# Transformer block: retention, latent attention and MLP with seven-product matmuls

A Trainium2 kernel in Tile, and a series of changes to it. Each change is traced through the code, then its result is given.

The kernel computes a block on 256 tokens; most fp32 operands are split into an F32R `hi` and `lo`, and TensorE sums three products of them in PSUM. Large products run through `stream`, which for each part n after part 0 loads weights through part n+6, prepares them through part n+4, issues the matmuls of part n and then the entries of `later` that are due. In `product`, a `Seven` step does seven block products in four parts from token combinations made by `combine`; an `Eight` step does eight in two parts, and `partial` with `done` joins the PSUM banks at the end of each half. Weights pass through the rings `raw` (5 slots), `hi` and `lo` (4 each) and extra pairs of a room; 16 KiB activations share the six slots of `act16`, and PSUM is split into four `mm` and four `at` banks. Inside `manual_schedule` the engines keep code order, and waits between engines are generated from the tiles' reads and writes.

## The inputs

The reference program's inputs, by name, type and shape:

~~~text
x: float32 [1, 256, 2048]
positions: int32 [1, 256]
norm_mix_g: float32 [1, 2048]
w_in: float32 [1, 2048, 11328]
ret_norm_g: float32 [1, 2048]
w_ret_o: float32 [1, 2048, 2048]
q_a_norm_g: float32 [1, 512]
w_q_b: float32 [1, 512, 3072]
kv_a_norm_g: float32 [1, 512]
w_kv_b: float32 [1, 512, 4096]
w_mla_o: float32 [1, 2048, 2048]
w_out: float32 [1, 2048, 2048]
norm_mlp_g: float32 [1, 2048]
w_up: float32 [1, 2048, 8192]
w_down: float32 [1, 8192, 2048]
norm_f_g: float32 [2048]
~~~

## The kernel

This version passes the check below. Parts that the changes do not touch are left out, as marked.

~~~python
import math
from contextlib import ExitStack
import numpy as np
import concourse.bass as bass
import concourse.bacc as bacc
import concourse.tile as tile
from concourse import mybir
from concourse._compat import with_exitstack
from concourse.bass_utils import run_bass_kernel_spmd
F32 = mybir.dt.float32
F32R = mybir.dt.float32r
BF16 = mybir.dt.bfloat16
I32 = mybir.dt.int32
AF = mybir.ActivationFunctionType
ALU = mybir.AluOpType
P = 128
S = 256
D = 2048
KT = D // P
LORA = 512
LT = LORA // P
RH = 8
MH = 16
CHUNK = 64
DFF = 8192
FT = DFF // P
SU = 3
SJ = KT // 2
ST = SU * 1024 // P
EARLY, LATE = 3, 2
AHEAD = 4
PAIRED = 6
MAKE = 7, 2 * EARLY + 18
SUMS = (4, 7, 10), (0, 1, 2)
MANUAL = {getattr(mybir.EngineType, n) for n in ('Activation', 'DVE', 'PE', 'SP', 'Pool')}
SSF = 68
DP = FT // 2
KP = KT // 2
SEVEN = {"rv": ((2, 4, 5), (1, 3, 5)), "gr": ((3, 5), (1, 3, 5)), "yr": ((1, 3, 5), (1, 3, 5)), "gm": ((3, 5, 6), (1, 3, 5))}
DS = (4, 7, 9, 12, 14, 17, 19, 22, 24, 27), (3, 5, 7, 9, 11, 13, 15, 17, 19, 21, 24, 27)
KEPT = 3
MORE = 3
EPS = 1e-6
QK_SCALE = float(192.0 ** -0.5)
LOWEST = -3.4e38
WARM = 8
MASKED = -3.0e38
MAGIC = 12582912.0
INV_2PI = float(np.float32(1.0 / (2.0 * math.pi)))
C1 = 6.25
C2 = 17.0 / 512.0
C3 = float(np.float32(2.0 * math.pi - C1 - C2))
PI_F = 3.1415925
V_MIX, V_RET, V_QA, V_KV, V_MLP, V_INV = 0, 16, 32, 36, 40, 56
N_VEC = 60
LEAD = S + 3 * P
LEAD_TILES = (0, 6, 12)
LEAD_CHUNKS = (0, 1, 2, 4, 6, 8, 10, 12, 14, 16)
C_ID, C_MASK = 0, 128
N_CONST = 512
# ... lines 61 to 68 left out
def _rope_cols():
# ... lines 70 to 73 left out
    c[:, 0] = np.tile(inv64, 2)
    c[:, 1] = np.tile(inv32, 4)
# ... lines 76 to 90 left out
def block_kernel(ctx: ExitStack, tc: tile.TileContext, A):
    nc = tc.nc
    V, SC, G, PE = nc.vector, nc.scalar, nc.gpsimd, nc.tensor
    act = ctx.enter_context(tc.tile_pool(name="act", bufs=6))
    wp = ctx.enter_context(tc.tile_pool(name="wp", bufs=3))
    cp = ctx.enter_context(tc.tile_pool(name="cp", bufs=1))
    pmm = ctx.enter_context(tc.tile_pool(name="pmm", bufs=4, space=bass.MemoryType.PSUM))
    pat = ctx.enter_context(tc.tile_pool(name="pat", bufs=4, space=bass.MemoryType.PSUM))
    def big(name, dt=F32, shape=(P, KT, S)):
        return act.tile(list(shape), dt, tag="act16", name=name)
    class Pair:
        def __init__(self, name):
            self.t = [big(f"{name}{i}", F32R, (P, KT // 2, 2, S)) for i in range(2)]
        def both(self, k):
            return self.t[k // 8][:, k % 8].rearrange("p j n -> p (j n)")
        def hi(self, k, sl=slice(None)):
            return self.t[k // 8][:, k % 8, 0, sl]
        def lo(self, k, sl=slice(None)):
            return self.t[k // 8][:, k % 8, 1, sl]
        def span(self, k, n):
            b = self.t[k // 8][:, k % 8 : k % 8 + n]
            return b[:, :, 0], b[:, :, 1]
    class Lora:
        def __init__(self, t):
            self.t = t
        def both(self, k):
            return self.t[:, k].rearrange("p j n -> p (j n)")
        def hi(self, k, sl=slice(None)):
            return self.t[:, k, 0, sl]
        def lo(self, k, sl=slice(None)):
            return self.t[:, k, 1, sl]
    def mmps(name):
        return pmm.tile([P, 512], F32, tag="mm", name=name)
    def atps(name):
        return pat.tile([P, 512], F32, tag="at", name=name)
    uid = [0]
    def wtile(kind, shape):
        uid[0] += 1
        dt, bufs = (F32, 5) if kind == "raw" else (F32R, 4)
        return wp.tile(shape, dt, tag=kind, bufs=bufs, name=f"{kind}{uid[0]}")
    def weights(src, shape, into=None):
        raw = wtile("raw", shape)
        hi, lo = into or (wtile(kind, shape) for kind in ("hi", "lo"))
        load = nc.sync.dma_start(raw, src)
        if uid[0] < 40:
            tc.keep_in_program_order(load)
        SC.copy(hi, raw)
        V.tensor_tensor(out=lo, in0=raw, in1=hi.bitcast(F32), op=ALU.subtract)
        return hi, lo
    HK = KT // 2
    def t_pass1(out, w, x, k0, n, start):
        for k in range(n):
            PE.matmul(out, w[0][:, k], x.both(k0 + k), start=start and k == 0, stop=False)
    def t_pass2(out, w, x, k0, n, stop):
        for k in range(n):
            PE.matmul(out[:, :S], w[1][:, k], x.hi(k0 + k), start=False, stop=stop and k == n - 1)
    def t_half(out, src, x, half):
        w = weights(src[:, half * HK : (half + 1) * HK], [P, HK, P])
        t_pass1(out, w, x, half * HK, HK, half == 0)
        t_pass2(out, w, x, half * HK, HK, half == 1)
# ... lines 151 to 156 left out
    def lora_pair(src, x):
        hi, lo = weights(src, [P, 2, LT, P])
        ps = mmps(f"lt{uid[0]}")
        for i in range(2):
# ... lines 161 to 164 left out
            for k in range(LT):
                PE.matmul(out, lo[:, i, k], x.hi(k), start=False, stop=k == LT - 1)
            yield i, out
    def n_unit(outs, src, x, k0, nk, start, stop):
        for kh in range(0, nk, 2):
            w = weights(src[:, kh : kh + 2], [P, 2, 512])
            first, last = start and kh == 0, stop and kh == nk - 2
            for t, out in enumerate(outs):
                n_tile(out, w, x, t, k0 + kh, 2, first, last)
    def n_tile(out, w, x, t, k0, nk, start, stop):
        ts = slice(t * P, (t + 1) * P)
        for k in range(nk):
            PE.matmul(out, x.hi(k0 + k, ts), w[0][:, k], start=start and k == 0, stop=False)
            PE.matmul(out, x.lo(k0 + k, ts), w[0][:, k], start=False, stop=False)
        for k in range(nk):
            PE.matmul(out, x.hi(k0 + k, ts), w[1][:, k], start=False, stop=stop and k == nk - 1)
    PRODUCTS = ((3, 0, 0), (4, 0, 1), (2, 1, 0), (5, 1, 1), (6, 2, 0), (1, 2, 1), (7, 3, 0))
    def combine(pair, j, o):
        n = o.shape[1]
        x, q = wtile("raw", [P, n, 2, 2, P]), wtile("raw", [P, n, 4, P])
        hi, lo = pair.span(2 * j, 2 * n)
        V.tensor_tensor(
            out=x.rearrange("p j k t n -> p (j k) (t n)"), in0=hi.bitcast(F32), in1=lo.bitcast(F32), op=ALU.add
        )
        a11, a12, a21, a22 = (x[:, :, k, t] for t in range(2) for k in range(2))
        a2, a5, a6, a4 = (q[:, :, f] for f in range(4))
        yield
        V.tensor_tensor(out=a2, in0=a11, in1=a12, op=ALU.subtract)
        V.tensor_tensor(out=a5, in0=a11, in1=a21, op=ALU.subtract)
        yield
        V.tensor_tensor(out=a6, in0=a2, in1=a21, op=ALU.subtract)
        V.tensor_tensor(out=a4, in0=a6, in1=a22, op=ALU.add)
        yield
        split(o[:, :, 0], o[:, :, 1], q)
    class Combos:
        FORM = {2: 0, 5: 1, 6: 2, 4: 3}
        RAW = {1: (1, 0), 3: (0, 1), 7: (1, 1)}
        def __init__(self, name, pair):
            self.name, self.pair, self.t = name, pair, []
        def make(self, c):
            if c % 2 == 0:
                self.t.append(big(f"{self.name}{c // 2}", F32R, (P, KT // 4, 2, 4, P)))
            return combine(self.pair, 2 * c, self.t[-1][:, c % 2 * 2 : c % 2 * 2 + 2])
        def get(self, f, j):
            if f in self.RAW:
                k, t = self.RAW[f]
                ts = slice(t * P, (t + 1) * P)
                return self.pair.hi(2 * j + k, ts), self.pair.lo(2 * j + k, ts)
            o = self.t[j // 4][:, j % 4]
            return o[:, 0, self.FORM[f]], o[:, 1, self.FORM[f]]
    slot = [0]
    env = {}
    def rings(pool, more, sraw, forms, big=None):
        slot[0] = -1
        env.update(pool=pool, more=more, sraw=sraw, forms=forms, big=big)
    def pair(shape):
        pool, more = env["pool"], env["more"]
        slot[0] += 1
        if slot[0] % (4 + more) < 4:
            return [wtile(kind, shape) for kind in ("hi", "lo")]
        if env["big"]:
            t = env["big"][:, slot[0] % (4 + more) - 4]
            n = math.prod(shape[1:])
            return [t[:, i, :n].rearrange("p (a b) -> p a b", a=shape[1]) for i in range(2)]
        return [
            pool.tile(shape, F32R, tag=f"more{kind}", bufs=more, name=f"more{kind}{uid[0]}_{slot[0]}")
            for kind in ("hi", "lo")
        ]
    class Step:
        def __init__(self, qs, src, x, j, between, end):
            self.qs, self.src, self.x, self.j, self.between, self.end = qs, src, x, j, between, end
            self.ws = {}
        def load(self, part):
# ... lines 238 to 240 left out
            if env["sraw"]:
                self.ra = env["pool"].tile([P, 2, 512], F32, tag="sraw", bufs=2, name=f"sraw{uid[0]}")
            else:
                self.ra = wtile("raw", [P, 2, 512])
            nc.sync.dma_start(self.ra, self.src[:, :2])
            nc.sync.dma_start(self.rb, self.src[:, 2:])
            forms = env["forms"]
            self.fa, self.fb = (forms[:, (2 * self.j + i) % forms.shape[1]] for i in range(2))
        def prep(self, part):
            if part == 0:
# ... lines 251 to 261 left out
        def middle(self):
            pass
        def mm(self, part):
            if part == 0 and self.j == 0:
                self.qs.update({f: (mmps if f in (3, 4, 2, 5) else atps)(f"zs{uid[0]}{f}") for f in (3, 4, 2, 5, 6, 1, 7)})
            if part == 1:
                self.between()
            hi, lo = self.ws.pop(part)
            first, last = self.j == 0, self.j == SJ - 1
            for f, i, o in PRODUCTS:
                if i == part:
                    ah, al = self.x.get(f, self.j)
                    q = self.qs[f]
                    PE.matmul(q, ah, hi[:, o], start=first, stop=False)
                    PE.matmul(q, al, hi[:, o], start=False, stop=False)
                    PE.matmul(q, ah, lo[:, o], start=False, stop=last)
            if part == 3 and last:
                self.end()
    ROLE = {(0, 0): 0, (0, 1): 1, (1, 0): 4, (1, 1): 7}
# ... lines 281 to 299 left out
        def __init__(self, pair, j, sets):
            self.pair, self.j, self.sets = pair, j, sets
        def load(self):
            pass
        mix = prep = cut = load
        def block(self, k, t):
            ts = slice(t * P, (t + 1) * P)
            return self.pair.hi(2 * self.j + k, ts), self.pair.lo(2 * self.j + k, ts)
# ... lines 308 to 312 left out
    class Eight:
        def __init__(self, banks, src, h, into=None):
            self.banks, self.src, self.h, self.into, self.raw, self.ws = banks, src, h, into, {}, {}
        def load(self, part):
# ... lines 317 to 331 left out
        def add(self, part, t, c):
            hi, lo = self.ws[part]
            i = c if part else 1 - c
            self.banks.add(ROLE[t, c], self.h.block(part, t), (hi[:, i], lo[:, i]))
        def mm(self, part):
# ... lines 337 to 340 left out
            self.after(part)
        def after(self, part):
            pass
    class Seven(Step):
        def __init__(self, banks, src, h, n, end=None):
            super().__init__(None, src, None, n, None, end)
            self.banks, self.h = banks, h
        def load(self, part):
            if part == 0:
                self.h.load()
            super().load(part)
# ... lines 352 to 356 left out
        def middle(self):
            self.h.cut()
        def mm(self, part):
            hi, lo = self.ws.pop(part)
            for f, i, o in PRODUCTS:
                if i == part:
                    self.banks.add(f, self.h.get(f), (hi[:, o], lo[:, o]))
            if part == 3 and self.end:
                self.end()
    def partial(banks, tmp):
        q = banks.q
        def tt(o, a, b, op):
            V.tensor_tensor(out=o, in0=a, in1=b, op=op)
        t3, e, f, q5 = (tmp[:, i] for i in range(4))
        banks.rest = {(0, 0): q5, (0, 1): e, (1, 0): f, (1, 1): t3}
        SC.copy(t3, q[3])
        tt(e, q[6], t3, ALU.add)
        SC.copy(q5, q[5])
        tt(f, q[2], e, ALU.subtract)
        yield
        tt(e, e, q5, ALU.subtract)
        tt(q5, q5, f, ALU.add)
        yield
    later = []
    def soon(n):
        for entry in list(later):
            entry[0] -= 1
            if entry[0] < 0:
                later.remove(entry)
                entry[1]()
    def stream(parts, after):
        loaded = prepped = 0
        for n, (it, h) in enumerate(parts):
            ahead = AHEAD if n else 2
            while loaded < min(len(parts), n + ahead + 3):
                parts[loaded][0].load(parts[loaded][1])
                loaded += 1
            while prepped < min(len(parts), n + ahead + 1):
                parts[prepped][0].prep(parts[prepped][1])
                prepped += 1
            it.mm(h)
            after(n)
            soon(n)
    def product(parts, name, src, x, sets, tmp, at, done, order):
        count = sum(isinstance(p, Seven) for p, h in parts if h == 0)
        for half in range(2):
            banks = Banks(name, half, KP, len(at[half]))
            def end(banks=banks, half=half):
                sums = partial(banks, tmp)
                late = max(at[half]) > KP - 3
                later.extend([d if late else 2 * d + 1, lambda: next(sums)] for d in range(2))
            def last(part, banks=banks, half=half):
                if part:
                    for t in range(2):
                        for c in range(2):
                            later.append([2 * t + c, lambda t=t, c=c: done(banks, t, c, 2 * half + c)])
            s = list(range(sets.shape[1]))[: len(at[half])]
            n = [j for j in order if j not in s]
            for m in range(KP):
                if m in at[half]:
                    j = s.pop(0)
                    st = Seven(banks, src[half, j], Tokens(x, j, sets), count, end if m == max(at[half]) else None)
                    parts += [(st, h) for h in range(4)]
                    count += 1
                else:
                    j = n.pop(0)
                    st = Eight(banks, src[half, j], Tokens(x, j, sets))
                    parts += [(st, h) for h in range(2)]
            st.after = last
        return parts
    def s_end(qs, out, tmp):
        t3, e, f, q5 = (tmp[:, i] for i in range(4))
        c11, c12, c21, c22 = (out[:, t, c] for t in range(2) for c in range(2))
        def tt(eng, o, a, b, op=ALU.add):
            eng.tensor_tensor(out=o, in0=a, in1=b, op=op)
# ... lines 432 to 438 left out
        tt(V, c11, q5, f)
        yield
        tt(V, e, e, q5, ALU.subtract)
        yield
        tt(V, c12, c12, e)
        yield
        tt(V, c22, c22, t3)
        yield
    def join(out, ps):
        t = rope_pool.tile([P, S], F32, tag="join", bufs=2, name="join")
        SC.copy(t, ps[:, S:])
        V.tensor_tensor(out=out, in0=ps[:, :S], in1=t, op=ALU.add)
    def joined(ps):
        t = rope_pool.tile([P, S], F32, tag="val", bufs=2, name="val")
        join(t, ps)
        return t
    def split(hi, lo, val, scale=None):
        if scale is None:
            SC.copy(hi, val)
            V.tensor_tensor(out=lo, in0=val, in1=hi.bitcast(F32), op=ALU.subtract)
        else:
            SC.activation(hi, val, AF.Copy, scale=scale)
            V.scalar_tensor_tensor(
                lo, in0=val, scalar=scale, in1=hi.bitcast(F32), op0=ALU.mult, op1=ALU.subtract
            )
    ones = cp.tile([P, P], F32, name="ones")
    G.memset(ones, 1.0)
    negh = cp.tile([P, 2], F32, name="negh")
    G.memset(negh, -0.5)
    halfpi = cp.tile([P, 1], F32, name="halfpi")
    G.memset(halfpi, math.pi / 2.0)
    warm = cp.tile([P, 1], F32, name="warm")
    SC.activation(warm, halfpi, AF.Copy)
    rctx = ExitStack()
    rope_pool = rctx.enter_context(tc.tile_pool(name="rope", bufs=2))
    cold = rope_pool.tile([P, 512], BF16, tag="cold", bufs=1, name="cold")
# ... lines 475 to 479 left out
    xcp = xctx.enter_context(tc.tile_pool(name="xcp", bufs=1))
    xc = xcp.tile([P, 3, 2, 4, P], F32R, name="xc")
    ictx = ExitStack()
    ip = ictx.enter_context(tc.tile_pool(name="ip", bufs=1))
# ... lines 484 to 488 left out
    lead = [act.tile([P, 4096], F32, tag="act16", name=f"lead{i}") for i in range(3)]
    vec0 = lead[0][:, :N_VEC]
    x = Pair("x")
    posi = ip.tile([P, S], I32, name="posi")
    firsts = [mmps(f"first{j}") for j in range(3)]
    def lead_at(k):
        i = sum(k >= b for b in LEAD_TILES[1:])
        return lead[i], (N_VEC if i == 0 else 0) + (k - LEAD_TILES[i]) * LEAD
    def lead_x(k):
        t, o = lead_at(k)
        return t[:, o : o + S]
# ... lines 500 to 518 left out
    vec = cp.tile([P, N_VEC], F32, name="vec")
    tc.keep_in_program_order(G.tensor_copy(vec, vec0))
    posf = ip.tile([P, S], F32, name="posf")
    angs = []
    def angles(j):
        ang = ip.tile([P, S], F32, name=f"ang{j}")
        V.tensor_scalar(ang, posf, vec[:, V_INV + j : V_INV + j + 1], None, op0=ALU.mult)
        kk = ip.tile([P, S], F32, name=f"kk{j}")
# ... lines 527 to 534 left out
    early = ip.tile([P, 6, S], F32, name="early")
    for j in range(3):
        join(early[:, j], firsts[j])
    con = cp.tile([P, N_CONST], F32, name="con")
# ... lines 539 to 541 left out
    def rms(out, ss, n, width):
        V.tensor_scalar(out, ss, 1.0 / n, EPS, op0=ALU.mult, op1=ALU.add)
        G.tensor_tensor(out=out, in0=out, in1=negh[:, :width], op=ALU.pow)
# ... lines 545 to 551 left out
    xn = ip.tile([P, 2, D], F32, name="xn")
    ssx = ip.tile([P, 2], F32, name="ssx")
    def load_x(t):
        tc.keep_in_program_order(nc.sync.dma_start(xn[:, t], A["x"][t * P : (t + 1) * P]))
        SC.activation(xn[:, t], xn[:, t], AF.Square, accum_out=ssx[:, t : t + 1])
# ... lines 557 to 565 left out
    rx = cp.tile([P, 2], F32, name="rx")
    rms(rx, ssx, D, 2)
    rr = ip.tile([P, 2, P], F32, name="rr")
# ... lines 569 to 573 left out
    rxb = rope_pool.tile([P, S], F32, tag="rxb", bufs=1, name="rxb")
    V.tensor_copy(rxb, pb[:, :S])
    tabs = []
    def table(j):
        ang, kk = angs[j]
        sgn = vec[:, V_INV + 2 + j : V_INV + 3 + j]
        cos, sin = (
            (ip if j == 0 else rope_pool).tile([P, S], F32, tag=f"{name}{j}", bufs=1, name=f"{name}{j}")
# ... lines 582 to 591 left out
    def rope(out, ps, cos, sin, step):
        tmp = rope_pool.tile([P, S], F32, tag="rope", name="rope")
        for d in range(0, P, step):
            s = d + step if (d // step) % 2 == 0 else d - step
            V.tensor_tensor(
                out=tmp[d : d + step], in0=ps[s : s + step], in1=sin[s : s + step], op=ALU.mult
            )
        V.tensor_tensor(out=out, in0=ps, in1=cos, op=ALU.mult)
        V.tensor_tensor(out=out, in0=out, in1=tmp, op=ALU.add)
    qk = big("qk", shape=(P, 2, RH, S))
    for u in range(6, 2 * RH):
        if u in (8, 10):
            for _ in combine(x, u - 8, xc[:, u - 8 : u - 6 if u == 8 else 3]):
                pass
        ps = mmps(f"qk{u}")
        t_unit(ps, A["w_rqk"][u], x)
        if u < 12:
            rope(qk[:, u % 2, u // 2 - 3], early[:, u - 6], *tabs[0], 64)
        rope(qk[:, u % 2, u // 2], joined(ps), *tabs[0], 64)
    ictx.close()
    rv = big("rv", shape=(P, 2, D))
    def tokens(out, act):
        def done(banks, t, c, col):
            o = out[:, t, col * 512 : (col + 1) * 512]
            V.tensor_tensor(out=o, in0=banks.q[ROLE[t, c]], in1=banks.rest[t, c], op=ALU.add)
            later.append([1, lambda: SC.activation(o, o, act, scale=rx[:, t : t + 1])])
        return done
    def run(parts, after=lambda n: None):
        with tc.manual_schedule(engines=MANUAL):
            stream(parts, after)
            while later:
                soon(0)
    def room(name, more, sraw, big=None):
        ctx = ExitStack()
        pool = ctx.enter_context(tc.tile_pool(name=name, bufs=1))
        tmp = pool.tile([P, 4, 512], F32, name=f"{name}sums")
        rings(pool, more, sraw, pool.tile([P, 2, 2, 512], F32, name=f"{name}forms"), big)
        return ctx, pool, tmp
    kctx, kp, tmp = room("ka", 3, False)
    run(product([], "rv", A["w_rv"], x, xc, tmp, SEVEN["rv"], tokens(rv, AF.Copy), range(KP)))
    kctx.close()
    ry = Pair("ry")
    def n_cols(name, src, x, c, between=()):
        pss = [mmps(f"{name}{c}{t}") for t in range(2)]
        todo = iter(between)
        for kq in range(4):
            n_unit(pss, src[4 * c + kq], x, 4 * kq, 4, kq == 0, kq == 3)
            fn = next(todo, None)
            if fn:
                fn()
        return pss
    with tc.tile_pool(name="rp", bufs=1) as rp:
        dec = rp.tile([P, RH, 256], F32, name="dec")
        nc.sync.dma_start(dec, A["dec"])
        preps, sgs, sds, ons = {}, {}, {}, {}
        def ret_gates():
            for g in range(RH // 2):
                pss = [mmps(f"rg{g}{t}") for t in range(2)]
                for kq in range(4):
                    for kh in range(2):
                        src = A["w_rg"][4 * g + kq][:, 2 * kh : 2 * kh + 2]
                        n_unit(pss, src, x, 4 * kq + 2 * kh, 2, kq == kh == 0, (kq, kh) == (3, 1))
                        if (kq, kh) != (3, 1):
                            yield
                sgs[g] = rp.tile([P, 2, 512], F32, tag="sg", bufs=2, name=f"sg{g}")
                for t in range(2):
                    SC.activation(sgs[g][:, t], pss[t], AF.Silu, scale=rx[:, t : t + 1])
                yield
        def ret_prep(h):
            q, k = qk[:, 0, h], qk[:, 1, h]
            qs = rp.tile([P, 2, S], F32R, tag="qs", bufs=2, name=f"qs{h}")
            ks = rp.tile([P, 2, P], F32R, tag="ks", bufs=2, name=f"ks{h}")
            vs = rp.tile([P, 2, 2, S], F32R, tag="vs", bufs=2, name=f"vs{h}")
            split(ks[:, 0], ks[:, 1], k[:, :P])
            split(qs[:, 0], qs[:, 1], q)
            split(vs[:, 0], vs[:, 1], rv[:, :, h * S : (h + 1) * S])
            preps[h] = qs, ks, vs
        def ret_scores(h):
            q, k = qk[:, 0, h], qk[:, 1, h]
            qs, ks, _ = preps[h]
            pS = atps(f"rs{h}")
            mm3(pS[:, :S], (ks[:, 0], ks[:, 1]), (qs[:, 0], qs[:, 1]))
            PE.matmul(pS[:, S:384], k[:, P:], q[:, P:], start=True, stop=True)
            sd = rp.tile([P, 384], F32, tag="sd", bufs=2, name=f"sd{h}")
            V.tensor_tensor(out=sd[:, :S], in0=pS[:, :S], in1=dec[:, h], op=ALU.mult)
            V.tensor_tensor(out=sd[:, S:], in0=pS[:, S:384], in1=dec[:, h, :P], op=ALU.mult)
            sp = rp.tile([P, 2, 384], F32R, tag="sp", bufs=2, name=f"sp{h}")
            split(sp[:, 0], sp[:, 1], sd)
            sds[h] = sp
        def ret_values(h):
            sd = sds.pop(h)
            pO = atps(f"ro{h}")
            vs = preps.pop(h)[2]
            v0, v1 = ((vs[:, 0, t], vs[:, 1, t]) for t in range(2))
            s00, s01, s11 = ((sd[:, 0, b * P : b * P + P], sd[:, 1, b * P : b * P + P]) for b in range(3))
            mm3(pO[:, :S], s00, v0)
            mm3(pO[:, S:], s01, v0, stop=False)
            mm3(pO[:, S:], s11, v1, start=False)
            on = rp.tile([P, 2, S], F32, tag="on", bufs=3, name=f"on{h}")
            mv = rp.tile([P, 2, 2], F32, tag="mv", bufs=2, name=f"mv{h}")
            rs = rp.tile([P, 2], F32, tag="rs", bufs=2, name=f"rsd{h}")
            for t in range(2):
                st = rp.tile([P, 6], F32, tag="st", bufs=2, name=f"st{h}{t}")
                V.bn_stats(st, pO[:, t * S : (t + 1) * S])
                V.bn_aggr(mv[:, t], st)
            V.tensor_scalar(rs, mv[:, :, 1], EPS, None, op0=ALU.add)
            G.tensor_tensor(out=rs, in0=rs, in1=negh, op=ALU.pow)
            for t in range(2):
                V.tensor_scalar(
                    on[:, t],
                    pO[:, t * S : (t + 1) * S],
                    mv[:, t, 0:1],
                    rs[:, t : t + 1],
                    op0=ALU.subtract,
                    op1=ALU.mult,
                )
            ons[h] = on
        def ret_out(h):
            on = ons.pop(h)
            sg = sgs[h // 2][:, :, h % 2 * S : h % 2 * S + S]
            V.tensor_tensor(out=on, in0=on, in1=sg, op=ALU.mult)
            pT = atps(f"rt{h}")
            for j in range(2):
                for t in range(2):
                    o = j * S + t * P
                    PE.transpose(pT[:, o : o + P], on[:, t, j * P : (j + 1) * P], ident)
            for j in range(2):
                e = 2 * h + j
                split(ry.hi(e), ry.lo(e), pT[:, j * S : (j + 1) * S], scale=vec[:, V_RET + e : V_RET + e + 1])
        ret_prep(0)
        gates = ret_gates()
        for h in range(RH):
            next(gates)
            next(gates)
            ret_scores(h)
            if h + 1 < RH:
                ret_prep(h + 1)
            if h > 1:
                ret_out(h - 2)
            next(gates)
            next(gates)
            ret_values(h)
        spare = big("spare", F32R, (P, 2, 2, 1024))
        m1 = big("m1", shape=(P, 2, D))
        ret_out(RH - 2)
        ret_out(RH - 1)
    kctx, kp, tmp = room("kb", 2, False, spare)
    yc = kp.tile([P, max(map(len, SEVEN["yr"])), 2, 4, P], F32R, name="yc")
    def gated(banks, t, c, col):
        o, p = m1[:, t, col * 512 : (col + 1) * 512], banks.rest[t, c]
        V.tensor_tensor(out=p, in0=banks.q[ROLE[t, c]], in1=p, op=ALU.add)
        V.tensor_tensor(out=o, in0=o, in1=p, op=ALU.mult)
    parts = product([], "gr", A["w_gret"], x, xc, tmp, SEVEN["gr"], tokens(m1, AF.Sigmoid), range(KP))
    making = iter([])
    def after(n):
        nonlocal making
        if n == 20:
            making = combine(ry, 0, yc[:, :2])
        elif n == 32 and yc.shape[1] > 2:
            making = combine(ry, 2, yc[:, 2:])
        if n % 2 == 0:
            next(making, None)
    run(product(parts, "yr", A["w_ret_o"], ry, yc, tmp, SEVEN["yr"], gated, range(KP)), after)
    kctx.close()
    with ExitStack() as mctx:
        cc = big("cc", F32R, shape=(P, 2 * LT, 2, S))
        kpe = rope_pool.tile([P, S], F32, tag="kpe", bufs=1, name="kpe")
        lp = ExitStack()
        lpool = lp.enter_context(tc.tile_pool(name="lp", bufs=1))
        def lora_norm(s, parts):
            n = len(parts) // 2
            cn = lpool.tile([P, 2, LORA], F32, name=f"cn{s}")
            ss = lpool.tile([P, 2, n], F32, name=f"ss{s}")
            for i, (t, c0, ps) in enumerate(parts):
                o = cn[:, t, c0 : c0 + ps.shape[1]]
                SC.activation(
                    o, ps, AF.Square, scale=rx[:, t : t + 1], accum_out=ss[:, t, i // 2 : i // 2 + 1]
                )
            r = lpool.tile([P, 2], F32, name=f"rc{s}")
            if n == 1:
                rms(r, ss[:, :, 0], LORA, 2)
            else:
                V.tensor_tensor(out=r, in0=ss[:, :, 0], in1=ss[:, :, 1], op=ALU.add)
                rms(r, r, LORA, 2)
            V.tensor_tensor(out=r, in0=r, in1=rx, op=ALU.mult)
            for t, c0, ps in parts:
                V.tensor_scalar(cn[:, t, c0 : c0 + ps.shape[1]], ps, r[:, t : t + 1], None, op0=ALU.mult)
            return cn
        def lora_turn(s, cn):
            pTs = [atps(f"lt{s}{jj}") for jj in range(2)]
            for jj, pT in enumerate(pTs):
                for j in range(2):
                    for t in range(2):
                        o = j * S + t * P
                        k = 2 * jj + j
                        PE.transpose(pT[:, o : o + P], cn[:, t, k * P : (k + 1) * P], ident)
            yield
            for jj, pT in enumerate(pTs):
                for j in range(2):
                    k = 2 * jj + j
                    g = (V_QA, V_KV)[s] + k
                    o = cc[:, LT * s + k]
                    split(o[:, 0], o[:, 1], pT[:, j * S : (j + 1) * S], scale=vec[:, g : g + 1])
            yield
        pkv = [[mmps(f"kv{t}"), mmps(f"kw{t}")] for t in range(2)]
        for k in range(0, KT, 2):
            for half in range(2):
                w = weights(A["w_ckv"][k // 2, half], [P, 2, 288])
                for t in range(2):
                    n_tile(pkv[t][half][:, :288], w, x, t, k, 2, k == 0, k == KT - 2)
        kn = lpool.tile([P, 2, 2, 64], F32, name="kn")
        for t in range(2):
            for j in range(2):
                SC.activation(kn[:, t, j], pkv[t][1][:, 224:288], AF.Copy, scale=rx[:, t : t + 1])
        cn = lora_norm(1, [(t, 288 * j, pkv[t][j][:, : 288 - 64 * j]) for j in range(2) for t in range(2)])
        def late_turn():
            for _ in lora_turn(1, cn):
                pass
            pk = atps("pk")
            for t in range(2):
                PE.transpose(pk[:, t * P : (t + 1) * P], kn[:, t].rearrange("p j n -> p (j n)"), ident)
            rope(kpe, pk[:, :S], *tabs[1], 32)
        pcq = [atps(f"cq{t}") for t in range(2)]
        for k in range(0, KT, 2):
            w = weights(A["w_cq"][k // 2], [P, 2, 512])
            for t in range(2):
                n_tile(pcq[t], w, x, t, k, 2, k == 0, k == KT - 2)
            if k == 2:
                late_turn()
        gm = big("gm", shape=(P, 2, D))
        kctx, kp, tmp = room("kc", 2, False)
        turning = None
        def after(n):
            nonlocal turning
            if n == 0:
                turning = lora_turn(0, lora_norm(0, [(t, 0, pcq[t]) for t in range(2)]))
            elif n in (2, 3):
                next(turning)
        run(product([], "gm", A["w_gmla"], x, xc, tmp, SEVEN["gm"], tokens(gm, AF.Sigmoid), range(KP)), after)
        kctx.close()
        lp.close()
        xctx.close()
        mp = mctx.enter_context(tc.tile_pool(name="mp", bufs=1))
        my = Pair("my")
        heads, probs, outs = {}, {}, {}
        vkp = big("vkp", F32R, (P, 8, 512))
        kps = vkp[:, 4].rearrange("p (j n) -> p j n", j=2)
        split(kps[:, 0], kps[:, 1], kpe)
        def mla_scores(h):
            q0, qs, k0, ks = heads.pop(h)
            pe0, ps = heads[h // 2, "pe"]
            b = slice(64 * (h % 2), 64 * (h % 2) + 64)
            pS = atps(f"ms{h}")
            PE.matmul(pS[:, :P], q0, k0, start=True, stop=False)
            PE.matmul(pS[:, :P], pe0[b, :P], kpe[b, :P], start=False, stop=True)
            mm3(pS[:, P:384], (qs[:, 0], qs[:, 1]), (ks[:, 0], ks[:, 1]), stop=False)
            mm3(pS[:, P:384], (ps[b, 0], ps[b, 1]), (kps[b, 0], kps[b, 1]), start=False)
            pr = mp.tile([P, 384], F32, tag="pr", bufs=3, name=f"pr{h}")
            mx = mp.tile([P, 4], F32, tag="mx", bufs=4, name=f"mx{h}")
            parts = (slice(0, P), slice(P, 384))
            for j, sl in enumerate(parts):
                V.tensor_tensor_reduce(
                    pr[:, sl], pS[:, sl], mask[:, sl], QK_SCALE, LOWEST, ALU.add, ALU.max, mx[:, j : j + 1]
                )
            V.tensor_scalar(mx[:, :2], mx[:, :2], -1.0, None, op0=ALU.mult)
            for j, sl in enumerate(parts):
                SC.activation(
                    pr[:, sl], pr[:, sl], AF.Exp, bias=mx[:, j : j + 1],
                    accum_out=mx[:, 2 + j : 3 + j],
                )
            V.reciprocal(mx[:, 2:], mx[:, 2:])
            for j, sl in enumerate(parts):
                SC.activation(pr[:, sl], pr[:, sl], AF.Copy, scale=mx[:, 2 + j : 3 + j])
            probs[h] = pr
        def mla_turn(h):
            pr = probs[h]
            pT = atps(f"mt{h}")
            for b in range(3):
                PE.transpose(pT[:, b * P : (b + 1) * P], pr[:, b * P : (b + 1) * P], ident)
            pt = mp.tile([P, P], F32, tag="pt", bufs=2, name=f"pt{h}")
            SC.copy(pt, pT[:, S:384])
            pp = mp.tile([P, 2, S], F32R, tag="pp", bufs=2, name=f"pp{h}")
            split(pp[:, 0], pp[:, 1], pT[:, :S])
            probs[h] = pt, pp
        def mla_values(h):
# ... lines 877 to 891 left out
        def mla_projections(g):
            j0 = 2 * (g % 2)
            for i, ps in lora_pair(A["w_qpe"][g // 2, :, j0 : j0 + 2], cq):
                pe = mp.tile([P, S], F32, tag="pe", bufs=3, name=f"pe{g}{i}")
# ... lines 896 to 900 left out
            for jj in range(2):
                js = slice(2 * jj, 2 * jj + 2)
                qh = []
                for i, ps in lora_pair(A["w_qn"][g, :, js], cq):
                    h = 4 * g + 2 * jj + i
                    q0 = mp.tile([P, P], F32, tag="q0", bufs=6, name=f"q0{h}")
                    qs = mp.tile([P, 2, P], F32R, tag="qs", bufs=6, name=f"qs{h}")
# ... lines 908 to 911 left out
                for i, ps in lora_pair(A["w_kn"][g, :, js], ckv):
                    h = 4 * g + 2 * jj + i
                    k0 = mp.tile([P, P], F32, tag="k0", bufs=6, name=f"k0{h}")
                    ks = mp.tile([P, 2, S], F32R, tag="ks", bufs=6, name=f"ks{h}")
# ... lines 916 to 925 left out
            v1 = mp.tile([P, 512], F32, tag="v1", bufs=2, name=f"v1{g}")
            SC.copy(v1, pss[1])
            heads[g, "v"] = vs, v1
        def mo_part(c, kp):
            src = A["w_mla_o"][4 * c + kp // 2][:, kp % 2 * 2 : kp % 2 * 2 + 2]
            n_unit(mo[c], src, my, 2 * kp, 2, kp == 0, kp == 7)
# ... lines 932 to 939 left out
        SLOTS = (
# ... lines 941 to 1000 left out
    zp = ctx.enter_context(tc.tile_pool(name="zp", bufs=1))
    hidd = ctx.enter_context(tc.tile_pool(name="hidd", bufs=1, space=bass.MemoryType.DRAM))
    hc = Combos("hc", hT)
    ssh = cp.tile([P, 2, 4], F32, name="ssh")
    rh2 = cp.tile([P, 2], F32, name="rh2")
# ... lines 1006 to 1022 left out
    hid = [hidd.tile([P, 2, S], F32, name=f"hid{i}") for i in range(FT // 2)]
    forms = big("forms", shape=(P, 4, 2, 512))
    def store(pair, n, t):
        SC.activation(t, t, AF.Square)
        G.dma_start(hid[pair][:, n : n + t.shape[1]], t)
    def square(pair, ps):
        t = zp.tile([P, 2, S], F32, tag="hs", bufs=5, name=f"hs{pair}")
        SC.activation(t, ps.rearrange("p (j n) -> p j n", j=2), AF.Relu)
        store(pair, 0, t)
    class Unit:
        def __init__(self, i, order, between=None):
            self.i, self.order, self.between, self.raw, self.ws = i, order, between, {}, {}
        def load(self, part):
            self.raw[part] = wtile("raw", [P, HK, P])
            nc.sync.dma_start(self.raw[part], A["w_up"][self.i][:, part * HK : (part + 1) * HK])
        def prep(self, part):
            hi, lo = pair([P, HK, P])
            split(hi, lo, self.raw.pop(part))
            self.ws[part] = hi, lo
# ... lines 1042 to 1051 left out
        def evict(self):
            pair, n = divmod(ST + self.i, 2)
            t = zp.tile([P, 2, S], F32, tag="hs", bufs=5, name=f"hs{pair}{n}")
            SC.copy(t, self.ps.rearrange("p (j n) -> p j n", j=2))
            V.tensor_tensor(out=t[:, 0], in0=t[:, 0], in1=t[:, 1], op=ALU.add)
            def rest():
                SC.activation(t[:, :1], t[:, :1], AF.Relu)
                store(pair, n, t[:, :1])
            later.append([2, rest])
    turns = []
    def turn(u, jj):
        pT = atps(f"zt{u}{jj}")
        for j in range(2):
# ... lines 1065 to 1070 left out
    def step(u, j, qs):
        def end():
            sums = s_end(qs, zo[:, 0].rearrange("p (t c) n -> p t c n", t=2), zo[:, 1])
            next(sums)
            later.extend([d, lambda: next(sums)] for d in SUMS[u == SU - 1])
            turns.extend(lambda jj=jj: turn(u, jj) for jj in range(4))
        def between():
            if turns and j:
                turns.pop(0)()
        return Step(qs, A["w_up_s"][u, j], hc, j, between, end)
    def drain(n):
        def fn(part):
            for _ in range(n[part]):
                turns.pop(0)()
        return fn
# ... lines 1086 to 1109 left out
    hp = ctx.enter_context(tc.tile_pool(name="hp", bufs=1))
    combs, sets = {}, {}
    ssf = cp.tile([P, 2, SSF], F32, name="ssf")
    rf = cp.tile([P, 2], F32, name="rf")
    class Hidden:
        def __init__(self, j):
            self.j = j
        def load(self):
            self.raw = hp.tile([P, 2, S], F32, tag="hl", bufs=4, name=f"hl{uid[0]}")
            nc.sync.dma_start(self.raw, hid[self.j])
        def prep(self):
            self.t = hp.tile([P, 2, 2, S], F32R, tag="dd", bufs=4, name=f"dd{uid[0]}")
            split(self.t[:, 0], self.t[:, 1], self.raw)
        def mix(self):
            self.q = None
            if self.j not in sets:
# ... lines 1126 to 1129 left out
                self.q = q = hp.tile([P, 4, P], F32, tag="dq", bufs=1, name=f"dq{uid[0]}")
# ... lines 1131 to 1136 left out
        def cut(self):
            if self.q is not None:
                split(sets[self.j][:, 0], sets[self.j][:, 1], self.q)
        def block(self, k, t):
            ts = slice(t * P, (t + 1) * P)
            return self.t[:, 0, k, ts], self.t[:, 1, k, ts]
# ... lines 1143 to 1149 left out
        def mm(self, part):
            pass
    def residual(half, t, c):
        o = (2 * half + c) * 512
        return hn2[:, t, o : o + 512]
    def fold(half, t, c, p):
        h = residual(half, t, c)
        V.scalar_tensor_tensor(h, in0=p, scalar=rh2[:, t : t + 1], in1=h, op0=ALU.mult, op1=ALU.add)
# ... lines 1158 to 1161 left out
        def square():
            SC.activation(ps, h, AF.Square, accum_out=ssf[:, t, n : n + 1])
        return square
    def scale(t, c):
        h = residual(0, t, c)
        V.tensor_tensor(out=h, in0=h, in1=gt[:, 0, c * 512 : (c + 1) * 512], op=ALU.mult)
    def placed(order, was, at):
        s = [order[m] for m in was]
        n = [j for j in order if j not in s]
        s += [n.pop(DP // 2 - 2) for _ in range(len(at) - len(was))]
        return [(s if m in at else n).pop(0) for m in range(DP)]
    def sums(t, n):
        r = rf[:, t : t + 1]
        if n == 2:
# ... lines 1176 to 1193 left out
    for half, banks in enumerate(both):
        at = DS[half]
        def end(banks=banks):
            sums = partial(banks, gt[:, 1].rearrange("p (i n) -> p i n", i=4))
            def spread(t):
                for c in range(2):
                    fold(banks.half, t, c, banks.rest[t, c])
            later.extend([2 * d + 1, lambda: next(sums)] for d in range(2))
            later.extend([2 * d + 5, lambda d=d: spread(d)] for d in range(2))
# ... lines 1203 to 1216 left out
    def after(n):
        nonlocal making, zo, keep, hn2, gt
        if n == 0:
            mlp_turn(3)
            keep = hidd.tile([P, 2, D], F32, name="hnkeep")
            SC.dma_start(keep, hn)
            zo = big("zo", shape=(P, 2, 4, 512))
        elif n in MAKE:
            making = hc.make(2 + MAKE.index(n))
        if n < 2 * EARLY or n % 2 == 0:
            next(making, None)
        if hooks.get(n) == 0:
            hn2 = big("hn2", shape=(P, 2, D))
            G.dma_start(hn2, keep)
            gt = big("gt", shape=(P, 2, D))
            G.dma_start(gt[:, 0], A["norm_f_g"].partition_broadcast(P))
        elif hooks.get(n) == 1:
            for t in range(2):
                for c in range(2):
                    def one(t=t, c=c):
                        later.append([1, finish(0, t, c, c)])
                    later.append([2 * t + c, one])
                    later.append([6 + 2 * t + c, lambda t=t, c=c: scale(t, c)])
# ... lines 1240 to 1265 left out
def _t_units(w):
    k, n = w.shape
    return np.ascontiguousarray(w.reshape(k // P, P, n // P, P).transpose(2, 1, 0, 3))
def _n_units(w):
    k, n = w.shape
    u = w.reshape(k // 512, 4, P, n // 512, 512).transpose(3, 0, 2, 1, 4)
    return np.ascontiguousarray(u.reshape(-1, P, 4, 512))
def _s_steps(w):
    k, n = w.shape
    b = w.reshape(k // 256, 2, P, n // 1024, 2, 512)
    q = np.stack([b[:, 0, :, :, 1], b[:, 1, :, :, 0], b[:, 1, :, :, 1], b[:, 0, :, :, 0]], axis=3)
    return np.ascontiguousarray(q.transpose(2, 0, 1, 3, 4))
def _cols(v):
    return np.asarray(v).reshape(-1, P).T
def kernel(x, positions, norm_mix_g, w_in, ret_norm_g, w_ret_o, q_a_norm_g, w_q_b,
# ... lines 1281 to 1287 left out
    def four(w):
        u = _t_units(np.ascontiguousarray(w).reshape(LORA, -1))
        return np.ascontiguousarray(u.reshape(-1, 4, P, LT, P).transpose(0, 2, 1, 3, 4))
# ... lines 1291 to 1322 left out
    A = {
        n: nc.dram_tensor(n, a.shape, mybir.dt.from_np(a.dtype), kind="ExternalInput").ap()
        for n, a in ins.items()
    }
    A["out"] = nc.dram_tensor("out", (S, D), F32, kind="ExternalOutput").ap()
# ... lines 1328 to 1332 left out
~~~

## The check

Each version is built for the chip and then run in the instruction-level simulator with its race detector on. The run must end, and the outputs must be finite and agree with the reference within bounds. A version can fail by a data race (a PSUM bank conflict among them), a semaphore race, a deadlock, NaN or inf, wrong values, a read of memory that it has not written, or a refusal by the build. The simulator fills memory that was never written with NaN and refuses most reads of bytes that still belong to an earlier tile. Tile gives a tile its slot at its first write; tiles of one tag take their slots in the order in which the code first writes them, while other ready work may be reordered; a deadlock over slots is found when the kernel is built.

## Change 1, to the kernel above

~~~diff
--- before.py
+++ after.py
@@ -36,7 +36,7 @@
 SSF = 68
 DP = FT // 2
 KP = KT // 2
-SEVEN = {"rv": ((2, 4, 5), (1, 3, 5)), "gr": ((3, 5), (1, 3, 5)), "yr": ((1, 3, 5), (1, 3, 5)), "gm": ((3, 5, 6), (1, 3, 5))}
+FIRST, RET, NEXT = (3, 4, 5), (3, 4, 5), (1, 3, 5)
 DS = (4, 7, 9, 12, 14, 17, 19, 22, 24, 27), (3, 5, 7, 9, 11, 13, 15, 17, 19, 21, 24, 27)
 KEPT = 3
 MORE = 3
@@ -628,7 +628,7 @@
         rings(pool, more, sraw, pool.tile([P, 2, 2, 512], F32, name=f"{name}forms"), big)
         return ctx, pool, tmp
     kctx, kp, tmp = room("ka", 3, False)
-    run(product([], "rv", A["w_rv"], x, xc, tmp, SEVEN["rv"], tokens(rv, AF.Copy), range(KP)))
+    run(product([], "rv", A["w_rv"], x, xc, tmp, (FIRST, NEXT), tokens(rv, AF.Copy), range(KP)))
     kctx.close()
     ry = Pair("ry")
     def n_cols(name, src, x, c, between=()):
@@ -736,22 +736,21 @@
         ret_out(RH - 2)
         ret_out(RH - 1)
     kctx, kp, tmp = room("kb", 2, False, spare)
-    yc = kp.tile([P, max(map(len, SEVEN["yr"])), 2, 4, P], F32R, name="yc")
+    yc = kp.tile([P, 3, 2, 4, P], F32R, name="yc")
     def gated(banks, t, c, col):
         o, p = m1[:, t, col * 512 : (col + 1) * 512], banks.rest[t, c]
         V.tensor_tensor(out=p, in0=banks.q[ROLE[t, c]], in1=p, op=ALU.add)
         V.tensor_tensor(out=o, in0=o, in1=p, op=ALU.mult)
-    parts = product([], "gr", A["w_gret"], x, xc, tmp, SEVEN["gr"], tokens(m1, AF.Sigmoid), range(KP))
+    parts = product([], "gr", A["w_gret"], x, xc, tmp, (RET, NEXT), tokens(m1, AF.Sigmoid), range(KP))
     making = iter([])
     def after(n):
         nonlocal making
-        if n == 20:
+        if n == 14:
             making = combine(ry, 0, yc[:, :2])
-        elif n == 32 and yc.shape[1] > 2:
+        elif n == 26:
             making = combine(ry, 2, yc[:, 2:])
-        if n % 2 == 0:
-            next(making, None)
-    run(product(parts, "yr", A["w_ret_o"], ry, yc, tmp, SEVEN["yr"], gated, range(KP)), after)
+        next(making, None)
+    run(product(parts, "yr", A["w_ret_o"], ry, yc, tmp, (NEXT, NEXT), gated, range(KP)), after)
     kctx.close()
     with ExitStack() as mctx:
         cc = big("cc", F32R, shape=(P, 2 * LT, 2, S))
@@ -778,21 +777,16 @@
                 V.tensor_scalar(cn[:, t, c0 : c0 + ps.shape[1]], ps, r[:, t : t + 1], None, op0=ALU.mult)
             return cn
         def lora_turn(s, cn):
-            pTs = [atps(f"lt{s}{jj}") for jj in range(2)]
-            for jj, pT in enumerate(pTs):
-                for j in range(2):
-                    for t in range(2):
-                        o = j * S + t * P
-                        k = 2 * jj + j
-                        PE.transpose(pT[:, o : o + P], cn[:, t, k * P : (k + 1) * P], ident)
-            yield
-            for jj, pT in enumerate(pTs):
+            for jj in range(2):
+                pT = atps(f"lt{s}{jj}")
                 for j in range(2):
                     k = 2 * jj + j
                     g = (V_QA, V_KV)[s] + k
+                    for t in range(2):
+                        o = j * S + t * P
+                        PE.transpose(pT[:, o : o + P], cn[:, t, k * P : (k + 1) * P], ident)
                     o = cc[:, LT * s + k]
                     split(o[:, 0], o[:, 1], pT[:, j * S : (j + 1) * S], scale=vec[:, g : g + 1])
-            yield
         pkv = [[mmps(f"kv{t}"), mmps(f"kw{t}")] for t in range(2)]
         for k in range(0, KT, 2):
             for half in range(2):
@@ -805,8 +799,7 @@
                 SC.activation(kn[:, t, j], pkv[t][1][:, 224:288], AF.Copy, scale=rx[:, t : t + 1])
         cn = lora_norm(1, [(t, 288 * j, pkv[t][j][:, : 288 - 64 * j]) for j in range(2) for t in range(2)])
         def late_turn():
-            for _ in lora_turn(1, cn):
-                pass
+            lora_turn(1, cn)
             pk = atps("pk")
             for t in range(2):
                 PE.transpose(pk[:, t * P : (t + 1) * P], kn[:, t].rearrange("p j n -> p (j n)"), ident)
@@ -818,16 +811,11 @@
                 n_tile(pcq[t], w, x, t, k, 2, k == 0, k == KT - 2)
             if k == 2:
                 late_turn()
+        cq = lora_norm(0, [(t, 0, pcq[t]) for t in range(2)])
+        lora_turn(0, cq)
         gm = big("gm", shape=(P, 2, D))
         kctx, kp, tmp = room("kc", 2, False)
-        turning = None
-        def after(n):
-            nonlocal turning
-            if n == 0:
-                turning = lora_turn(0, lora_norm(0, [(t, 0, pcq[t]) for t in range(2)]))
-            elif n in (2, 3):
-                next(turning)
-        run(product([], "gm", A["w_gmla"], x, xc, tmp, SEVEN["gm"], tokens(gm, AF.Sigmoid), range(KP)), after)
+        run(product([], "gm", A["w_gmla"], x, xc, tmp, (FIRST, NEXT), tokens(gm, AF.Sigmoid), range(KP)))
         kctx.close()
         lp.close()
         xctx.close()
~~~

The change replaces the `SEVEN` table with `FIRST`, `RET` and `NEXT`, starts the `combine` calls into `yc` earlier and steps them every part, and makes `lora_turn` a plain function run before the `gm` product. Two things are to be checked: whether the `raw` ring can serve `combine` among consecutive `Seven` loads, and whether `lt` and `pk` tiles find `at` banks while `pcq` holds two.

`raw` has five slots. `combine` writes `x` after part 14 and first writes `q` after part 15; `x` is last read after part 16, and `split` reads `q` after part 17. With `RET` the `Seven` steps cover parts 6 to 17, and `Eight` parts 18 to 21 follow. At part 14 `stream` has loaded through 20 and prepared through 18, so only the tiles of 19 and 20 are unread before `x`, and 20, `x` and 21 before `q`. At part 26, with part 30 already prepared, only `rb` of the step at 30 to 33 can still have reads to come. VectorE, a strict FIFO by the Trainium skill's page "PSUM — Partial Sum Buffer", waits for no slot whose reader stands behind it. `yr` first reads `yc` at part 46, after both splits.

`lora_turn` holds no `yield`, so a call runs its body. Of four `at` banks `cq0` and `cq1` take two, `lt10` and `lt11` the others. `pk` can take the bank of `lt10` after its splits, which read `pT`, `vec` and their own `hi` and need nothing of `pcq`. `lt00` and `lt01` come after those are read.

Verdict: it passes the check.

Result: the version passed the check.

## Change 2, on top of change 1

~~~diff
--- before.py
+++ after.py
@@ -36,7 +36,7 @@
 SSF = 68
 DP = FT // 2
 KP = KT // 2
-FIRST, RET, NEXT = (3, 4, 5), (3, 4, 5), (1, 3, 5)
+FIRST, RET, NEXT = (2, 4, 5), (3, 4, 6), (1, 3, 5)
 DS = (4, 7, 9, 12, 14, 17, 19, 22, 24, 27), (3, 5, 7, 9, 11, 13, 15, 17, 19, 21, 24, 27)
 KEPT = 3
 MORE = 3
@@ -214,18 +214,14 @@
             return o[:, 0, self.FORM[f]], o[:, 1, self.FORM[f]]
     slot = [0]
     env = {}
-    def rings(pool, more, sraw, forms, big=None):
-        slot[0] = -1
-        env.update(pool=pool, more=more, sraw=sraw, forms=forms, big=big)
+    def rings(pool, more, sraw, forms):
+        slot[0] = 0
+        env.update(pool=pool, more=more, sraw=sraw, forms=forms)
     def pair(shape):
         pool, more = env["pool"], env["more"]
         slot[0] += 1
         if slot[0] % (4 + more) < 4:
             return [wtile(kind, shape) for kind in ("hi", "lo")]
-        if env["big"]:
-            t = env["big"][:, slot[0] % (4 + more) - 4]
-            n = math.prod(shape[1:])
-            return [t[:, i, :n].rearrange("p (a b) -> p a b", a=shape[1]) for i in range(2)]
         return [
             pool.tile(shape, F32R, tag=f"more{kind}", bufs=more, name=f"more{kind}{uid[0]}_{slot[0]}")
             for kind in ("hi", "lo")
@@ -621,13 +617,13 @@
             stream(parts, after)
             while later:
                 soon(0)
-    def room(name, more, sraw, big=None):
+    def room(name, more, sraw):
         ctx = ExitStack()
         pool = ctx.enter_context(tc.tile_pool(name=name, bufs=1))
         tmp = pool.tile([P, 4, 512], F32, name=f"{name}sums")
-        rings(pool, more, sraw, pool.tile([P, 2, 2, 512], F32, name=f"{name}forms"), big)
-        return ctx, pool, tmp
-    kctx, kp, tmp = room("ka", 3, False)
+        rings(pool, more, sraw, pool.tile([P, 2, 2, 512], F32, name=f"{name}forms"))
+        return ctx, tmp
+    kctx, tmp = room("ka", 3, False)
     run(product([], "rv", A["w_rv"], x, xc, tmp, (FIRST, NEXT), tokens(rv, AF.Copy), range(KP)))
     kctx.close()
     ry = Pair("ry")
@@ -731,12 +727,11 @@
             next(gates)
             next(gates)
             ret_values(h)
-        spare = big("spare", F32R, (P, 2, 2, 1024))
         m1 = big("m1", shape=(P, 2, D))
         ret_out(RH - 2)
         ret_out(RH - 1)
-    kctx, kp, tmp = room("kb", 2, False, spare)
-    yc = kp.tile([P, 3, 2, 4, P], F32R, name="yc")
+    kctx, tmp = room("kb", 3, False)
+    yc = big("yc", F32R, (P, 3, 2, 4, P))
     def gated(banks, t, c, col):
         o, p = m1[:, t, col * 512 : (col + 1) * 512], banks.rest[t, c]
         V.tensor_tensor(out=p, in0=banks.q[ROLE[t, c]], in1=p, op=ALU.add)
@@ -814,7 +809,7 @@
         cq = lora_norm(0, [(t, 0, pcq[t]) for t in range(2)])
         lora_turn(0, cq)
         gm = big("gm", shape=(P, 2, D))
-        kctx, kp, tmp = room("kc", 2, False)
+        kctx, tmp = room("kc", 2, False)
         run(product([], "gm", A["w_gmla"], x, xc, tmp, (FIRST, NEXT), tokens(gm, AF.Sigmoid), range(KP)))
         kctx.close()
         lp.close()
~~~

The change drops `spare` and the `big` option, gives room `kb` three extra pairs, moves `yc` to the `act16` ring, starts `slot` at 0 and alters `FIRST` and `RET`. Two things are to be checked: whether `yc` and `m1` each get an `act16` slot from a tile already finished, and whether `partial` completes before `done` when the last `Seven` is at position 6.

`yc` holds 3·2·4·128 fp32 values, 12 KiB, within a 16 KiB `act16` slot. When `kb` opens, the six slots hold `x0`, `x1`, `qk`, `rv`, `ry0` and `ry1`. The last reader of `rv` is `ret_prep(7)` and the last of `qk` is `ret_scores(7)`; both are issued before `run`. `yc` is first written by the `split` after part 17, and `m1` by `done` after part 21. Two slots are finished and two tiles ask for them, so neither waits for `ry`, which `yr` still reads.

In the first half of `gr`, positions (3, 4, 6) put the last `Seven` at parts 16 to 19, and the `Eight` of position 7 at 20 and 21. `max(at[half])` is 6, above `KP - 3`, which is 5, so `late` holds and the delays are 0 and 1. `end` runs in part 19: `soon(19)` issues the first step of `partial` and `soon(20)` the second, which adds `f` into `q5`. `last` queues `done` in part 21, whose first call reads the finished `banks.rest`. Tuples ending in 5 keep delays 1 and 3, with four parts before `done`.

Verdict: it passes the check.

Result: the version passed the check.

## Change 3, on top of change 2

~~~diff
--- before.py
+++ after.py
@@ -36,7 +36,7 @@
 SSF = 68
 DP = FT // 2
 KP = KT // 2
-FIRST, RET, NEXT = (2, 4, 5), (3, 4, 6), (1, 3, 5)
+FIRST, NEXT = (2, 4, 5), (1, 3, 5)
 DS = (4, 7, 9, 12, 14, 17, 19, 22, 24, 27), (3, 5, 7, 9, 11, 13, 15, 17, 19, 21, 24, 27)
 KEPT = 3
 MORE = 3
@@ -214,14 +214,18 @@
             return o[:, 0, self.FORM[f]], o[:, 1, self.FORM[f]]
     slot = [0]
     env = {}
-    def rings(pool, more, sraw, forms):
-        slot[0] = 0
-        env.update(pool=pool, more=more, sraw=sraw, forms=forms)
+    def rings(pool, more, sraw, forms, big=None):
+        slot[0] = -1
+        env.update(pool=pool, more=more, sraw=sraw, forms=forms, big=big)
     def pair(shape):
         pool, more = env["pool"], env["more"]
         slot[0] += 1
         if slot[0] % (4 + more) < 4:
             return [wtile(kind, shape) for kind in ("hi", "lo")]
+        if env["big"]:
+            t = env["big"][:, slot[0] % (4 + more) - 4]
+            n = math.prod(shape[1:])
+            return [t[:, i, :n].rearrange("p (a b) -> p a b", a=shape[1]) for i in range(2)]
         return [
             pool.tile(shape, F32R, tag=f"more{kind}", bufs=more, name=f"more{kind}{uid[0]}_{slot[0]}")
             for kind in ("hi", "lo")
@@ -397,10 +401,9 @@
         count = sum(isinstance(p, Seven) for p, h in parts if h == 0)
         for half in range(2):
             banks = Banks(name, half, KP, len(at[half]))
-            def end(banks=banks, half=half):
+            def end(banks=banks):
                 sums = partial(banks, tmp)
-                late = max(at[half]) > KP - 3
-                later.extend([d if late else 2 * d + 1, lambda: next(sums)] for d in range(2))
+                later.extend([2 * d + 1, lambda: next(sums)] for d in range(2))
             def last(part, banks=banks, half=half):
                 if part:
                     for t in range(2):
@@ -736,13 +739,13 @@
         o, p = m1[:, t, col * 512 : (col + 1) * 512], banks.rest[t, c]
         V.tensor_tensor(out=p, in0=banks.q[ROLE[t, c]], in1=p, op=ALU.add)
         V.tensor_tensor(out=o, in0=o, in1=p, op=ALU.mult)
-    parts = product([], "gr", A["w_gret"], x, xc, tmp, (RET, NEXT), tokens(m1, AF.Sigmoid), range(KP))
+    parts = product([], "gr", A["w_gret"], x, xc, tmp, (FIRST, NEXT), tokens(m1, AF.Sigmoid), range(KP))
     making = iter([])
     def after(n):
         nonlocal making
-        if n == 14:
+        if n == 2:
             making = combine(ry, 0, yc[:, :2])
-        elif n == 26:
+        elif n == 22:
             making = combine(ry, 2, yc[:, 2:])
         next(making, None)
     run(product(parts, "yr", A["w_ret_o"], ry, yc, tmp, (NEXT, NEXT), gated, range(KP)), after)
@@ -782,33 +785,33 @@
                         PE.transpose(pT[:, o : o + P], cn[:, t, k * P : (k + 1) * P], ident)
                     o = cc[:, LT * s + k]
                     split(o[:, 0], o[:, 1], pT[:, j * S : (j + 1) * S], scale=vec[:, g : g + 1])
-        pkv = [[mmps(f"kv{t}"), mmps(f"kw{t}")] for t in range(2)]
+        pcq = [mmps(f"cq{t}") for t in range(2)]
+        for k in range(0, KT, 2):
+            w = weights(A["w_cq"][k // 2], [P, 2, 512])
+            for t in range(2):
+                n_tile(pcq[t], w, x, t, k, 2, k == 0, k == KT - 2)
+        cn = lora_norm(0, [(t, 0, pcq[t]) for t in range(2)])
+        pkv = [[mmps(f"kv{t}"), atps(f"kw{t}")] for t in range(2)]
         for k in range(0, KT, 2):
             for half in range(2):
                 w = weights(A["w_ckv"][k // 2, half], [P, 2, 288])
                 for t in range(2):
                     n_tile(pkv[t][half][:, :288], w, x, t, k, 2, k == 0, k == KT - 2)
+            if k == 0:
+                lora_turn(0, cn)
         kn = lpool.tile([P, 2, 2, 64], F32, name="kn")
         for t in range(2):
             for j in range(2):
                 SC.activation(kn[:, t, j], pkv[t][1][:, 224:288], AF.Copy, scale=rx[:, t : t + 1])
         cn = lora_norm(1, [(t, 288 * j, pkv[t][j][:, : 288 - 64 * j]) for j in range(2) for t in range(2)])
+        gm = big("gm", shape=(P, 2, D))
         def late_turn():
             lora_turn(1, cn)
             pk = atps("pk")
             for t in range(2):
                 PE.transpose(pk[:, t * P : (t + 1) * P], kn[:, t].rearrange("p j n -> p (j n)"), ident)
             rope(kpe, pk[:, :S], *tabs[1], 32)
-        pcq = [atps(f"cq{t}") for t in range(2)]
-        for k in range(0, KT, 2):
-            w = weights(A["w_cq"][k // 2], [P, 2, 512])
-            for t in range(2):
-                n_tile(pcq[t], w, x, t, k, 2, k == 0, k == KT - 2)
-            if k == 2:
-                late_turn()
-        cq = lora_norm(0, [(t, 0, pcq[t]) for t in range(2)])
-        lora_turn(0, cq)
-        gm = big("gm", shape=(P, 2, D))
+        late_turn()
         kctx, tmp = room("kc", 2, False)
         run(product([], "gm", A["w_gmla"], x, xc, tmp, (FIRST, NEXT), tokens(gm, AF.Sigmoid), range(KP)))
         kctx.close()
~~~

The change restores the `big` option in `rings` and `pair`, drops the `late` delay and `RET`, starts `combine` at parts 2 and 22, and computes `pcq` before `pkv`, whose `kw` tiles move to `at`. Two things are to be checked: whether `combine` at part 2 gets `raw` and `act16` slots without a cyclic wait, and whether `lora_turn` finds `at` banks while `kw` tiles accumulate.

With `FIRST` the parts of `gr` begin with `Eight` 0 to 3, `Seven` 4 to 7 and `Eight` 8 and 9. At part 2 `stream` has loaded through 8 and prepared through 6. `x` is written after part 2; the fifth `raw` tile before it is that of part 2, prepared at part 0. `q` follows after part 3; its fifth predecessor belongs to the step at 4 to 7, whose part 7 was prepared at part 3. `split` first writes `yc` after part 5, in the `act16` slot of `qk` or `rv`, whose readers were all issued before `run`. No wait points to later VectorE work.

`cq0`, `cq1`, `kv0` and `kv1` fill the four `mm` banks, and `kw0` and `kw1` take two of four `at` banks. `lora_turn(0, cn)` runs after `k == 0` and takes the other two for `lt00` and `lt01`. A first matmul clears written bits over its own 2 KiB bank only (the Trainium skill, "PSUM — Partial Sum Buffer"), and each tile is one bank, so the open sums in `kw` survive. `lt10`, `lt11` and `pk` follow once those tiles are read.

Verdict: it passes the check.

Result: the version passed the check.
